# A change to a kernel

A Trainium2 kernel in raw Bass. Each change is traced through the code before it is run; then its result is given, and at the end why.

## The inputs

From the reference program:

~~~python
D_MODEL = 1024
BATCH = 1
SEQ = 256
DEPTH = 1
HEAD_DIM = 64
N_HEADS_A = 8
N_KV_A = 2
GQA_GROUP = N_HEADS_A // N_KV_A
N_HEADS_B = 8
WIDTH_A = N_HEADS_A * HEAD_DIM
WIDTH_B = N_HEADS_B * HEAD_DIM
KV_WIDTH_A = N_KV_A * HEAD_DIM
IN_WIDTH = WIDTH_A + 2 * KV_WIDTH_A + 3 * WIDTH_B
D_FF = 2816
CONV_WIDTH = 3
GRID_W = 64
ROPE_THETA = 10000.0
ROPE_AXIS_DIM = HEAD_DIM // 2
Q_BLOCK = 128
DIL_BLOCK = 64
DILATED_PATTERNS = ((128, 1), (512, 4), (2048, 16))
NORM_EPS = 1e-6
NEG_INF = -1e30
DEPTH_2 = 2
CTX_LEN = 256
ATT_HEADS = 8
ATT_HEAD_DIM = 64
ATT_QK_DIM = ATT_HEADS * 2 * ATT_HEAD_DIM
ATT_V_DIM = ATT_HEADS * 2 * ATT_HEAD_DIM
ROPE_BASE = 10000.0
ROPE_PAIRS = ATT_HEAD_DIM // 4
SSD_D_INNER = 2 * D_MODEL
SSD_HEAD_DIM = 64
SSD_HEADS = SSD_D_INNER // SSD_HEAD_DIM
SSD_GROUPS = 8
SSD_STATE = 128
SSD_CONV = 5
SSD_CHUNK = 128
SSD_CONV_DIM = SSD_D_INNER + 2 * SSD_GROUPS * SSD_STATE
D_FF_2 = 4 * D_MODEL
N_BRANCH = 2
N_MOD = 6
_drawn_inputs = setup_inputs
def setup_inputs(seed=0):
    out = dict(first_inputs(seed))
    for name, value in second_inputs(seed + 1).items():
        if name != "x":
            out[name + "_2"] = value
    return out
def setup_inputs(seed=0):
    import zlib
    import numpy as np
    out = dict(_drawn_inputs(seed))
    spreads = {}
    factors = {'conv_b': 4.52,
     'norm_mix_g_2': 4.553,
     'conv_b_2': 8.0,
     'ssd_d_2': 8.0,
     'ssd_norm_g_2': 7.683,
     'lambda_q1_2': 4.79,
     'lambda_k1_2': 8.0,
     'lambda_q2_2': 8.0,
     'lambda_k2_2': 8.0,
     'attn_subln_g_2': 8.0}
    for name, (base, spread) in spreads.items():
        noise = np.random.default_rng([zlib.crc32(name.encode()), seed]).standard_normal(out[name].shape)
        drawn = base * np.exp(spread * noise) if base else spread * noise
        out[name] = __import__('jax').numpy.asarray(drawn.astype(out[name].dtype))
    for name, factor in factors.items():
        out[name] = (out[name] * factor).astype(out[name].dtype)
    return out
~~~

## The kernel

This version passes the check below. Parts that the changes do not touch are left out, as marked.

~~~python
from contextlib import ExitStack, contextmanager
import numpy as np
import concourse.bass as bass
from concourse import mybir
F32 = mybir.dt.float32
F32R = mybir.dt.float32r
ALU = mybir.AluOpType
ACT = mybir.ActivationFunctionType
AX = mybir.AxisListType
P = 128
SEQ = 256
T = 2 * SEQ
# ... lines 13 to 15 left out
TT = T // P
HD = 64
# ... lines 18 to 23 left out
GROUPS = 8
GH = 4
GW = GH * HD
# ... lines 27 to 66 left out
class Counts:
    def __init__(self, eng):
        self.eng, self.n, self.i, self.per = eng, {}, None, {}
    def skip(self, sem, k=1):
        self.n[sem.name] = self.n.get(sem.name, 0) + k
    def value(self, sem):
        n = self.n.get(sem.name, 0)
        if self.i is not None and self.per.get(sem.name):
            return self.i * self.per[sem.name] + n
        return n
    def made(self, sem, k=1):
        self.skip(sem, k)
        return sem, k
    def need(self, sem, k=1):
        self.skip(sem, k)
        return sem, self.value(sem)
# ... lines 83 to 96 left out
def two_blocks(nc, a, const, out):
    with ExitStack() as ctx:
        def sb(name, shape):
            return ctx.enter_context(nc.sbuf_tensor(name, shape, F32))
        def sem(name):
            return ctx.enter_context(nc.semaphore(name))
        PS = ctx.enter_context(nc.psum_tensor("PS", [P, 8, 512], F32))
        n_const = const.shape[1]
        K = sb("constants", [P, n_const])
        AT, n_work = {}, 0
        with ExitStack() as plain:
            def work(name, *shape):
# ... lines 109 to 111 left out
                return plain.enter_context(nc.sbuf_tensor(name, [P, *shape], F32))
# ... lines 113 to 115 left out
            big1 = work("big1", 8192)
            big2 = work("big2", 8192)
            mid_v = work("mid_v", 4096)
            mid_o = work("mid_o", 4096)
            mid_a = work("mid_a", 4096)
        R = ctx.enter_context(nc.sbuf_tensor("rounded", [P, n_work], F32R))
        def view(buf, at, *dims):
            n = int(np.prod(dims))
            flat = buf[:, at:at + n]
            if len(dims) == 1:
                return flat
            if len(dims) == 2:
                return flat.rearrange("p (a b) -> p a b", a=dims[0])
            return flat.rearrange("p (a b c) -> p a b c", a=dims[0], b=dims[1])
        ident, heads, ones, turn1, turn2, t_gt, t_lt, t_le, t_ge = (
# ... lines 131 to 184 left out
        by_head = sb("by_head", [P, TT, 7 * SSD_HEADS])
        dt, dta, wst = (by_head[:, :, n * 64:(n + 1) * 64] for n in range(3))
        of_group = sb("of_group", [P, TT, 7, GH])
        edec = sb("edec", [P, TT, 192])
        rms = ctanh_b[:, :]
        xin = view(mid_o, 0, TT, D)
        const_loaded, tables_loaded, x_loaded, vec_loaded, small_loaded = map(
# ... lines 192 to 205 left out
        squares, mean_sq, rms_ready, scaled = map(sem, ("squares", "mean_sq", "rms_ready", "scaled"))
        vec_ready, lam_sum, lam_exp, cond_tanh, cond_ready, mods_ready = map(
            sem, ("vec_ready", "lam_sum", "lam_exp", "cond_tanh", "cond_ready", "mods_ready"))
        head_sq, head_ms, head_rms, head_normed, rot_ready, rot_done = map(
            sem, ("head_sq", "head_ms", "head_rms", "head_normed", "rot_ready", "rot_done"))
        s_ready, max_ready, p_ready, a_ready, t_ready, at_ready, o_ready, o_done = map(
            sem, ("s_ready", "max_ready", "p_ready", "a_ready", "t_ready", "at_ready", "o_ready", "o_done"))
        y_squared, y_summed, tok_rms, tok_scaled = map(sem, ("y_squared", "y_summed", "tok_rms", "tok_scaled"))
        conv_mid, taps_done, gate_act = map(sem, ("conv_mid", "taps_done", "gate_act"))
# ... lines 215 to 220 stand in the diff
        xw_ready, xd_ready, st_ready, hin_ready, y_ready, y_done = map(
            sem, ("xw_ready", "xd_ready", "st_ready", "hin_ready", "y_ready", "y_done"))
        split_ready = sem("split_ready")
        round_ready = sem("round_ready")
# ... lines 225 to 229 left out
        relu_ready, squared = map(sem, ("relu_ready", "squared"))
        gated, out_ready, stored = map(sem, ("gated", "out_ready", "stored"))
        slab_loaded, slab_freed, slab_used, first_slab, up_slabs = [], [], [], {}, []
        def part_of_slab(at, n, kt, width):
            return view(R, at[n % len(at)], kt, width)
        def lo_slab(s, kt, width):
            return view(R, AT["ring"] + s * SLAB, kt, width)
# ... lines 237 to 248 left out
        raw1 = view(big1, 0, 14, SEQ)
        sq1 = view(big2, 0, 14, SEQ)
        v1 = view(mid_v, 0, LT, 640)
        rot1 = view(big1, 14 * SEQ, 3, 2 * SEQ)
# ... lines 253 to 255 left out
        qT = [view(big1, 0, KT, T), view(big1, 0, KT, SEQ)]
        kT = view(big1, KT * T, KT, T)
        v2 = view(mid_v, 0, TT, D)
        rot2 = edec[:, :, :].rearrange("p t n -> p (t n)")[:, 0:2 * SEQ].rearrange("p (a b) -> p a b", a=2)
        mod_rows = rot2
        o2 = view(mid_o, 0, TT, D)
# ... lines 262 to 265 left out
        yg = view(big2, 0, TT, SSD_IN)
        junk = view(mid_v, 0, SSD_IN)
# ... lines 268 to 271 left out
        y_diag = view(K, 9 * P, TT, P)
        def slabs_at(*names):
            return [AT[name] + n * SLAB for name in names for n in range(2)]
        mix_at = [slabs_at("big2"), [AT["mid_a"] + SLAB, AT["big1"] + SLAB] + slabs_at("big2")]
        first_q = [slabs_at("mid_v"), [AT["mid_a"] + SLAB, AT["mid_a"]]]
        gate_at = [slabs_at("big2"), [AT["big1"] + 2 * SLAB, AT["big1"] + 3 * SLAB] + slabs_at("big2")]
        mlp_at = [slabs_at("mid_o"), slabs_at("mid_a") + [AT["mid_o"] + SLAB, AT["mid_o"]]]
        first_mlp = [[AT["big1"] + 2 * SLAB, AT["big1"] + 3 * SLAB], mlp_at[1][0:2]]
        out_sq = [view(big1, 0, KT, T), view(mid_v, SLAB, KT, SEQ)]
        h_hi, h_lo = view(R, AT["mid_o"], KT, T), view(R, AT["big2"] + KT * T, KT, T)
        def by_layer(name, tiles_n, at=0):
            return [view(R, AT[name] + at, tiles_n, T), view(R, AT[name] + at, tiles_n, SEQ)]
        att_hi, att_lo = by_layer("big1", KT), by_layer("big1", KT, KT * T)
        y_hi = by_layer("big1", YT)
        def y_lo(l, f):
            cols = T if l == 0 else SEQ
            return view(R, (AT["mid_v"] if f < KT else AT["mid_a"]) + f % KT * cols, cols)
        hs_hi, hs_lo = view(R, AT["mid_o"], KT, T), view(R, AT["hT"], KT, T)
        def half_hi(s):
            return AT["ring"] + s * SLAB + SLAB // 2
        def group_hi(s, q):
            return half_hi(s) if q < 2 else AT["xT"] + (q - 2) * SLAB
        back = [view(mid_o, 0, KT, T), view(mid_o, 0, KT, SEQ)]
        merged_hi, merged_lo = by_layer("hT", KT), by_layer("mid_o", KT)
        hm_hi = [view(R, AT["mid_v"], KT, T), view(R, AT["mid_v"], KT, SEQ)]
        hm_lo = view(R, AT["hT"], KT, T)
        ffn_hi, ffn_lo = view(R, AT["big1"], FFT, SEQ), view(R, AT["big2"] + 8 * SEQ, FFT, SEQ)
        up_at = slabs_at("mid_o") + [AT["mid_a"]]
        up_rest_at = [AT["mid_a"] + SLAB, AT["mid_v"] + SLAB, AT["big1"] + 3 * SLAB]
        down_at = slabs_at("mid_a", "mid_o")
        hid_hi, hid_lo = ([view(R, AT[big], YT, T), view(R, AT[big], HIDT, SEQ)] for big in ("big1", "big2"))
        chans = [[view(mid_a, 4 * T * (n ^ l), 4, T) for n in range(2)] for l in range(LAYERS)]
        at = 9 * P
        ctanh = [K[:, at:at + T], ctanh_b[:, :]]
        sz = [view(big1, 7168, TT, GW), view(K, at + 4 * SEQ, TT, GW)]
        xtok = view(big1, 0, TT, GW)
# ... lines 308 to 322 stand in the diff
            return range(TT) if l == 0 else range(LT)
        F_STATES = [2, 3, 0]
        B_STATES = [3, 2, 1]
        HF = {3: 0, 0: 1, 1: 2}
        HB = {2: 3, 1: 4, 0: 5}
        def units2(l):
            return [(h, q) for h in range(HEADS) for q in range(TT if l == 0 else LT)]
        UNITS1 = [(kind, hp, q) for kind in "AB" for hp in range(4) for q in range(LT)]
        EARLY, LATE = 12, 12
        def spread(units, first, count):
            at = {}
            for n in range(count):
                at[n * units // count] = first + n
# ... lines 336 to 339 left out
        def _(sp):
# ... lines 341 to 352 left out
            sp.dma_start(xin[:, LT:TT, :], a["ctx_2"][0].rearrange("(t p) d -> p t d", p=P)).then_inc(x_loaded, 16)
# ... lines 354 to 359 left out
            def load(parts, tiles_after):
                s = len(done) % SLOTS
                freed(len(done))
                for dst, src in parts(s):
                    sp.dma_start(dst, src).then_inc(slot_loaded[s], 16)
                booked((tile_ready, total[0] + tiles_after), len(parts(s)))
# ... lines 366 to 375 left out
            def slabs(n, kt, width, src, tiles_done, body=SLOTS, parts=None):
                parts = parts or (lambda s, j: [(slot(s, kt, width), src(j))])
                turns = n // body
                first = body if turns >= 3 else n
                for j in range(first):
                    load(lambda s: parts(s, j), tiles_done(j + 1))
                if turns >= 3:
                    slope = tiles_done(2 * body) - tiles_done(body)
                    s0 = len(done) - body
                    with sp.Fori(1, turns) as i:
                        for q in range(body):
                            s = (s0 + q) % SLOTS
                            sp.wait_ge(tile_ready, i * slope + (total[0] + tiles_done(body + q - SLOTS + 1) - slope))
                            for dst, part in parts(s, i * body + q):
                                sp.dma_start(dst, part).then_inc(slot_loaded[s], 16)
                    for j in range(body, body * turns):
                        booked((tile_ready, total[0] + tiles_done(j + 1)), len(parts(0, 0)))
                    for j in range(body * turns, n):
                        load(lambda s: parts(s, j), tiles_done(j + 1))
# ... lines 395 to 398 left out
            slabs(1, KT, 256, None, lambda j: 2 * j, parts=lambda s, j: [
# ... lines 400 to 484 left out
        def _(pe):
# ... lines 486 to 535 left out
            def to_features(n, rhs, cols, freed, kt=KT, width=256, halves=1, loads=1, body=None,
# ... lines 537 to 561 left out
                def side_by_side():
# ... lines 563 to 566 left out
                    parts = []
# ... lines 568 to 745 left out
            for l in range(LAYERS):
# ... lines 747 to 774 left out
                def outputs2(u):
                    h, q = units[u]
                    k0, nt = (0, TT) if q < LT else (LT, LT)
# ... lines 778 to 789 left out
                for u in range(n_u + 1):
                    if u + 2 < n_u:
                        scores2(u + 2)
                    if u < n_u:
                        turn_weights(u, TT if units[u][1] < LT else LT)
# ... lines 795 to 800 left out
                to_tokens(1, 64, TT, dve_freed)
# ... lines 802 to 807 left out
                def decay_sums(n):
# ... lines 809 to 813 left out
                    for m, lhs, r0, w in ((0, t_gt, 0, 32), (32, t_le, 0, 32), (64, t_lt, 32, 32), (96, t_ge, 32, 32),
                                          (128, ones, 0, 64)):
                        mm = pe.matmul(PS[:, 4 + t, m:m + w], lhs, dta[:, t, r0:r0 + w], start=True, stop=True)
# ... lines 817 to 820 left out
                ny = len(y_chunks(l))
                nz = ny // 2
# ... lines 823 to 826 left out
                def product(n, parts=range(2)):
# ... lines 828 to 830 left out
                    if parts[0] == 0:
# ... lines 832 to 837 left out
                    w_hi, w_lo = view(R, group_hi(s, q), KT, width), lo_slab(s, KT, width)
                    if n < 4:
                        m, cols = (P, q_cols) if n == 3 else (0, T)
                        for k in range(KT):
                            for w, x in ((w_hi, hs_hi), (w_hi, hs_lo), (w_lo, hs_hi)):
                                mm = pe.matmul(PS[:, b, 0:cols], w[:, k, m:m + P], x[:, k, 0:cols], start=(k == 0 and x is hs_hi and w is w_hi),
                                               stop=(k == KT - 1 and w is w_lo))
                    else:
                        for t in parts:
                            t0 = (2 * (n - 4) + t) * P
                            for k in range(KT):
                                for w, x in ((w_hi, hs_hi), (w_hi, hs_lo), (w_lo, hs_hi)):
                                    mm = pe.matmul(PS[:, b, t * GW:(t + 1) * GW], x[:, k, t0:t0 + P], w[:, k, :],
                                                   start=(k == 0 and x is hs_hi and w is w_hi),
                                                   stop=(k == KT - 1 and w is w_lo))
                    if n < 4 or parts[-1] == 1:
                        mm.then_inc(*c.made(tile_ready))
                def turn_group(p, first):
                    pe.wait_ge(*c.need(chan_ready, 2))
                    if not first:
# ... lines 858 to 865 left out
                    for t in range(TT):
                        mm = pe.transpose(PS[:, 5, t * P:(t + 1) * P], ch[:, 2, t * P:(t + 1) * P], ident)
                    mm.then_inc(*c.made(tok_turned))
                    pe.wait_ge(*c.need(chan_ready))
                    for t in range(ny):
                        mm = pe.matmul(PS[:, 6, t * P:(t + 1) * P], ch[:, 2, t * P:(t + 1) * P], ch[:, 3, t * P:(t + 1) * P],
# ... lines 872 to 883 stand in the diff
                    pe.wait_ge(*c.need(xw_ready, 6))
                    for n, t in enumerate(F_STATES + B_STATES):
                        mm = pe.matmul(PS[:, 3 + n // 2, (n % 2) * GW:(n % 2 + 1) * GW], btok[:, t, :], xw[:, n, :],
                                       start=True, stop=True)
                    mm.then_inc(*c.made(st_ready))
                def chunk(t, p):
                    pe.wait_ge(*c.need(m_ready))
                    if t == 0:
                        pe.wait_ge(*c.need(hin_ready, 2 * GH))
                    else:
                        pe.wait_ge(*c.need(y_done))
                    for r in range(GH):
                        pe.matmul(PS[:, 3 + t % 2, r * HD:(r + 1) * HD], ex[:, t % 2, r * P:(r + 1) * P],
                                  xtok[:, t, r * HD:(r + 1) * HD], start=True, stop=True)
                    for d, hs in enumerate((HF, HB)):
                        if t in hs:
                            mm = pe.matmul(PS[:, 5, d * GW:(d + 1) * GW], chans[l][p][:, 3, t * P:(t + 1) * P],
                                           hin[:, hs[t], :], start=True, stop=True)
                    mm.then_inc(*c.made(y_ready))
# ... lines 903 to 911 stand in the diff
                    chunk(0, p)
                    if ny > 2:
                        seg(2)
                    if products:
                        product(3)
                    if ny > 2:
                        chunk(1, p)
                        seg(3)
# ... lines 920 to 925 left out
                    chunk(ny - 1, p)
                    if products:
                        product(last, range(1, 2))
                        if next_one:
                            product(0)
                for n in range(4 + nz):
                    product(n)
# ... lines 933 to 939 stand in the diff
                with c.loop(GROUPS // 2 - 2, [(q, 2 * k) for q, k in counted]):
                    turn_of(1)
                    turn_of(0)
                turn_of(1)
                turn_of(0, next_one=False)
                def skip_gate(j, rows=range(KT)):
                    s, b = (s0 + j) % SLOTS, j % 3
                    if rows[0] == 0:
                        c.skip(slot_loaded[s], 16)
                        pe.wait_ge(*c.need(split_ready))
                        if j >= 3:
                            pe.wait_ge(*c.need(act_freed))
                        elif freed_before[j]:
                            pe.wait_ge(*c.need(dve_freed, freed_before[j]))
                    w_hi, w_lo = view(R, half_hi(s), KT, P), lo_slab(s, KT, P)
                    for k in rows:
                        for w, x in ((w_hi, hs_hi), (w_hi, hs_lo), (w_lo, hs_hi)):
                            mm = pe.matmul(PS[:, b, 0:q_cols], w[:, k, :], x[:, k, 0:q_cols],
                                           start=(k == 0 and x is hs_hi and w is w_hi), stop=(k == KT - 1 and w is w_lo))
                    if rows[-1] == KT - 1:
                        mm.then_inc(*c.made(tile_ready))
# ... lines 961 to 968 stand in the diff
                    chunk(0, 1)
                    seg(2)
                    skip_gate(3)
                    chunk(1, 1)
                    seg(3)
                    skip_gate(4)
                    chunk(2, 1)
                    skip_gate(5, range(KT // 2))
                    chunk(3, 1)
                    skip_gate(5, range(KT // 2, KT))
                else:
                    skip_gate(3)
                    chunk(0, 1)
                    skip_gate(4)
                    chunk(1, 1)
                    skip_gate(5)
                pe.wait_ge(*c.need(y_done))
                slab[0] += 4 * GROUPS + KT
                tile[0] += (4 + nz) * GROUPS + KT
                def turn_scaled(f):
# ... lines 989 to 991 left out
                    for t in range(ny):
# ... lines 993 to 995 left out
                pe.wait_ge(*c.need(tok_scaled, ny))
# ... lines 997 to 999 left out
                skip_gate(6)
                skip_gate(7)
# ... lines 1002 to 1006 left out
                to_features(4, lambda k: merged_hi[l][:, k, :], q_cols, dve_freed, rest=lambda k: merged_lo[l][:, k, :],
                            hi_at=gate_at[l], row_ready=rows(), aside=2, after=one_behind(out_sq[l], q_cols, first=2))
# ... lines 1009 to 1030 left out
        def _(act):
# ... lines 1032 to 1048 left out
            def root(cols):
                act.wait_ge(*c.need(mean_sq))
                act.activation(PS[:, 4, 0:cols], PS[:, 4, 0:cols], ACT.Sqrt, scale=1.0 / D, bias=eps[:, 0:1])\
# ... lines 1052 to 1057 left out
            def round_first(slabs, n, at):
                act.wait_ge(*slab_loaded[slabs[n]])
                act.activation(view(R, at[n], SLAB), ring[:, slabs[n] % SLOTS, :], ACT.Copy).then_inc(*c.made(round_ready))
            def unload(dst, cols, func=ACT.Copy, scale=1.0):
# ... lines 1062 to 1064 left out
                act.activation(dst, PS[:, b:b + 1, 0:cols], func, scale=scale).then_inc(*c.made(act_freed))
# ... lines 1066 to 1082 left out
            def turned_to(dst, n, gain=None, freed=turned_freed):
# ... lines 1084 to 1086 left out
                if gain is None:
                    act.activation(dst, PS[:, b, 0:n], ACT.Copy).then_inc(*c.made(freed))
                else:
                    act.activation(dst, PS[:, b, 0:n], ACT.Copy, scale=gain).then_inc(*c.made(freed))
# ... lines 1091 to 1100 left out
            for e, name in enumerate(("c_2", "c_ctx_2")):
                act.activation(craw[:, :, e], V[:, rows[name]:rows[name] + KT], ACT.Copy).then_inc(*c.made(act_step))
            act.wait_ge(*c.sofar(act_step))
            act.activation(ctan[:, :, :], craw[:, :, :], ACT.Tanh, scale=0.5).then_inc(*c.made(cond_tanh))
# ... lines 1105 to 1107 left out
            def unload_head(j):
# ... lines 1109 to 1112 left out
                act.activation(raw1[:, j, :], PS[:, b, 0:SEQ], ACT.Copy).then_inc(*c.made(act_freed))
            def head_roots(n):
                act.wait_ge(*c.need(head_ms))
                act.activation(sq1[:, 2 * n:2 * n + 2, :], PS[:, 4 + n % 4, :].rearrange("p (a b) -> p a b", a=2), ACT.Sqrt,
                               scale=1.0 / HD, bias=eps[:, 0:1]).then_inc(*c.made(head_rms))
# ... lines 1118 to 1142 left out
            def weightsT(u, n):
# ... lines 1144 to 1146 left out
                act.activation(amatT[:, u % 2, 0:n], PS[:, 6, 0:n], ACT.Copy).then_inc(*c.made(at_ready))
# ... lines 1148 to 1174 left out
            for k in range(KT):
                act.wait_ge(*c.need(scaled))
                act.activation(hm_hi[1][:, k, :], PS[:, 5 + k % 3, 0:SEQ], ACT.Copy).then_inc(*c.made(hi_ready))
# ... lines 1178 to 1200 left out
            for l in range(LAYERS):
                halves = 2 if l == 0 else 1
                q_cols = halves * SEQ
                ny = len(y_chunks(l))
# ... lines 1205 to 1284 left out
                act.activation(stat[:, 224:224 + ny * HEADS], stat[:, 192:192 + ny * HEADS], ACT.Sqrt, scale=1.0 / P,
# ... lines 1286 to 1289 left out
                c.skip(tok_scaled, ny)
                passed(TT)
                c.skip(dve_freed, TT)
# ... lines 1293 to 1295 left out
                def round_of_group(g, q):
                    s, words = (s0 + q) % SLOTS, SLAB // 2 if q < 2 else SLAB
                    loaded, at = slab_loaded[s0 + q]
                    act.wait_ge(loaded, g * (32 if q == 2 else 16) + at)
                    act.activation(view(R, group_hi(s, q), words), ring[:, s, 0:words], ACT.Copy).then_inc(*c.made(round_ready))
# ... lines 1301 to 1303 left out
                act.activation(dtx[2][:, :, :], dtx[1][:, :, :], ACT.Exp, scale=-1.0).then_inc(*c.made(dt_exp))
                for k in range(KT // 2):
                    act.activation(hs_hi[:, k, :], hT[:, k, :], ACT.Copy).then_inc(*c.made(hi_ready))
                act.wait_ge(*c.need(dt_one))
                act.activation(dtx[4][:, :, :], dtx[3][:, :, :], ACT.Ln).then_inc(*c.made(dt_ln))
                for k in range(KT // 2, KT):
                    act.activation(hs_hi[:, k, :], hT[:, k, :], ACT.Copy).then_inc(*c.made(hi_ready))
                act.wait_ge(*c.sofar(put_aside))
                for q in range(2):
                    round_of_group(0, q)
                for t in range(TT):
                    if t == TT - 1:
                        round_of_group(0, 2)
# ... lines 1317 to 1328 left out
                nz = ny // 2
# ... lines 1330 to 1334 left out
                def middle(g, p, j):
                    act.wait_ge(*c.need(tile_ready))
                    st, off = (2, j) if j < 2 else (1, 16 + 8 * (j - 2))
                    cols = cols_of(j)
                    act.activation(chans[l][p][:, j, 0:cols], PS[:, j % 3, 0:cols], ACT.Identity, scale=V[:, bass.ds(g * st + (cw + 64 + off), 1)],
                                   bias=V[:, bass.ds(g * st + (cb + off), 1)]).then_inc(*c.made(conv_mid))
                def tanh_of(p, j):
                    cols = cols_of(j)
                    act.wait_ge(*c.need(dve_freed))
                    _, used = c.need(chan_ready)
                    if c.i is not None or used > 0:
                        act.wait_ge(chan_ready, used)
                    act.activation(ctanh[j % 2][:, 0:cols], chans[l][p][:, j, 0:cols], ACT.Tanh).then_inc(*c.made(conv_tanh))
                def gate_of_z(p, b):
                    act.wait_ge(*c.need(tile_ready))
                    act.activation(sz[p][:, 2 * b:2 * b + 2, :], PS[:, (4 + b) % 3, :].rearrange("p (t n) -> p t n", t=2), ACT.Tanh,
                                   scale=0.5).then_inc(*c.made(z_tanh))
                def to_tok(first):
                    if not first:
                        act.wait_ge(*c.need(xd_ready, ny))
                    for n in range(2):
                        act.wait_ge(*c.need(tok_turned))
                        act.activation(xtok[:, 2 * n:2 * n + 2, :], PS[:, 3 + n, :].rearrange("p (t n) -> p t n", t=2), ACT.Copy)\
                            .then_inc(*c.made(tok_ready))
                    act.wait_ge(*c.need(tok_turned))
                    act.activation(btok[:, :, :], PS[:, 5, :].rearrange("p (t n) -> p t n", t=TT), ACT.Copy)\
                        .then_inc(*c.made(tok_ready))
# ... lines 1362 to 1367 stand in the diff
                        act.wait_ge(*c.sofar(act_step))
                        act.wait_ge(*c.sofar(done))
                        act.activation(squares_out, yg[:, t, bass.ds(g * GW, GW)], ACT.Square,
                                       accum_out=stat[:, bass.ds(g + (128 + t * GROUPS), 1)]).then_inc(*c.made(done))
                g0 = first_slab["gs", l]
                def round_of_gate(j):
                    s = (g0 + j) % SLOTS
                    act.wait_ge(*slab_loaded[g0 + j])
                    act.activation(view(R, half_hi(s), SLAB // 2), ring[:, s, 0:SLAB // 2], ACT.Copy).then_inc(*c.made(round_ready))
                def skip_gate(j):
                    act.wait_ge(*c.need(tile_ready))
                    act.activation(gs[:, j, 0:q_cols], PS[:, j % 3, 0:q_cols], ACT.Tanh, scale=0.5).then_inc(*c.made(act_freed))
                def turn_of(g, p, last=None, first=False):
# ... lines 1381 to 1404 stand in the diff
                        tanh_of(1 - p, 2)
                    tanh_of(1 - p, 3)
                    if after:
                        round_of_group(g + 1, 2)
                    else:
                        round_of_gate(2)
                    gate_of_z(1 - p, nz - 1)
                    c.skip(dve_freed, nz)
                    if after:
# ... lines 1414 to 1436 stand in the diff
                    middle(0, 0, j)
                    tanh_of(0, j)
                    if j == 2:
                        for q in range(2):
                            round_of_group(1, q)
                round_of_group(1, 2)
                for b in range(nz):
# ... lines 1444 to 1449 stand in the diff
                    turn_of(g, 1 - g % 2, g - 2)
                last_turn()
                act.activation(spare[:, 0:1], eps[:, 0:1], ACT.Sqrt)
                squares_of(GROUPS - 1, y_squared)
                c.skip(chan_ready, 2)
                c.skip(xd_ready, ny)
                tile[0] += (4 + nz) * GROUPS + KT
                act.wait_ge(*c.need(y_summed))
                act.activation(stat[:, 160:160 + ny], stat[:, 168:168 + ny], ACT.Sqrt, scale=1.0 / SSD_IN, bias=eps[:, 0:1])\
                    .then_inc(*c.made(tok_rms))
                c.skip(tok_scaled, ny)
# ... lines 1461 to 1467 left out
                for j in range(5, KT):
                    skip_gate(j)
# ... lines 1470 to 1473 left out
                for k in range(KT):
# ... lines 1475 to 1477 left out
                    act.activation(merged_hi[l][:, k, :], back[l][:, k, :], ACT.Copy).then_inc(*c.made(hi_ready))
# ... lines 1479 to 1498 left out
                def square(n):
# ... lines 1500 to 1504 left out
                    act.activation(hid_hi[l][:, n:n + 1, :], PS[:, b:b + 1, 0:q_cols], ACT.Copy).then_inc(*c.made(hi_ready))
# ... lines 1506 to 1534 left out
            for b in range(2):
                for t in range(LT):
# ... lines 1537 to 1539 left out
                    act.activation(res[:, t, 512 * b:512 * (b + 1)], PS[:, bk, :], ACT.Copy).then_inc(*c.made(out_ready))
# ... lines 1541 to 1543 left out
        def _(dve):
# ... lines 1545 to 1556 left out
            def bc_mid(ap, n):
                return ap.unsqueeze(1).broadcast_to([P, n, ap.shape[1]])
# ... lines 1559 to 1592 left out
            def rest_of(lo, x, hi):
                dve.wait_ge(*c.need(hi_ready))
                dve.tensor_tensor(lo, x, hi, ALU.subtract).then_inc(*c.made(lo_ready))
# ... lines 1596 to 1770 left out
            for l in range(LAYERS):
                halves = 2 if l == 0 else 1
                q_cols = halves * SEQ
                ny = len(y_chunks(l))
# ... lines 1775 to 1864 left out
                dve.tensor_tensor(dta[:, :, :], dt[:, :, :], bc_mid(neg_a[:, l, :], TT), ALU.mult).then_inc(*c.made(dta_ready))
# ... lines 1866 to 1878 left out
                dve.wait_ge(*c.need(dec_exp, TT))
# ... lines 1880 to 1883 left out
                nz = ny // 2
                cw = rows["conv_w_2"] + l * 160
                def heads_of(buf, t, c0, g, n=HD):
                    return buf[:, t, bass.ds(g * GH + c0, GH)].unsqueeze(2).broadcast_to([P, GH, n])
                def per_head(ap):
                    return ap.rearrange("p (r n) -> p r n", r=GH)
                def taps(g, p, j):
# ... lines 1891 to 1896 left out
                    for n, d in enumerate((-2, -1, 1, 2)):
# ... lines 1898 to 1918 left out
                def masks():
                    dve.wait_ge(*c.need(cb_ready))
                    cbp = PS[:, 6, 0:ny * P].rearrange("p (t l) -> p t l", t=ny)
                    step(dve.tensor_tensor(cb_lo[:, 0:ny, :], cbp, bc_mid(t_le, ny), ALU.mult))
                    dve.tensor_tensor(cb_up[:, 0:ny, :], cbp, bc_mid(t_ge, ny), ALU.mult).then_inc(*c.made(cb_masked))
                    settle(cb_masked)
                def weights(g, t):
                    dve.wait_ge(*c.need(dtu_ready))
                    for r in range(GH):
                        m = dt_up[:, t % 2, r * P:(r + 1) * P]
                        step(dve.scalar_tensor_tensor(out=m, in0=cb_lo[:, t, :], scalar=dt[:, t, g * GH + r:g * GH + r + 1], in1=m,
# ... lines 1930 to 1933 left out
                def starts(g):
                    dve.wait_ge(*c.need(st_ready))
                    st = [PS[:, 3 + n // 2, (n % 2) * GW:(n % 2 + 1) * GW] for n in range(6)]
                    for d in range(2):
                        step(dve.tensor_copy(hin[:, 3 * d, :], st[3 * d]))
                    for n in range(1, 3):
                        settle()
                        for d, order in enumerate((F_STATES, B_STATES)):
                            for r in range(GH):
                                e, m = 128 + 32 * d + g * GH + r, slice(r * HD, (r + 1) * HD)
                                ins = dve.scalar_tensor_tensor(out=hin[:, 3 * d + n, m], in0=hin[:, 3 * d + n - 1, m],
                                                               scalar=edec[:, order[n], e:e + 1], in1=st[3 * d + n][:, m],
                                                               op0=ALU.mult, op1=ALU.add)
                                if n == 2:
                                    ins.then_inc(*c.made(hin_ready))
                                else:
                                    step(ins)
                def outputs(g, p, t):
                    dve.wait_ge(*c.need(y_ready))
                    dve.wait_ge(*c.need(xd_ready))
                    step(dve.tensor_tensor(ys, PS[:, 3 + t % 2, 0:GW], xd[:, t % 2, :], ALU.add))
                    for d, hs in enumerate((HF, HB)):
                        if t in hs:
                            settle()
                            for r in range(GH):
                                e, m = 32 + 64 * d + g * GH + r, slice(r * HD, (r + 1) * HD)
                                step(dve.scalar_tensor_tensor(out=ys[:, m], in0=PS[:, 5, d * GW + r * HD:d * GW + (r + 1) * HD],
# ... lines 1961 to 1963 left out
                    dve.scalar_tensor_tensor(out=yg[:, t, bass.ds(g * GW, GW)], in0=ys, scalar=0.5, in1=sz[p][:, t, :],
                                             op0=ALU.mult, op1=ALU.mult).then_inc(*c.made(y_done))
                    settle(y_done)
                def turn_of(g, p, products=True):
                    nxt = g + 1
                    masks()
                    if products:
                        taps(nxt, 1 - p, 0)
# ... lines 1972 to 1979 stand in the diff
                    if products:
                        silu(1 - p, 1)
                        taps(nxt, 1 - p, 2)
                    if ny > 2:
# ... lines 1984 to 1996 left out
                    else:
                        if products:
                            taps(nxt, 1 - p, 3)
                        outputs(g, p, 1)
                        if products:
# ... lines 2002 to 2007 stand in the diff
                for b in range(nz):
                    gate_of_z(0, b)
                for g in range(GROUPS - 1):
                    turn_of(g, g % 2)
                turn_of(GROUPS - 1, 1, products=False)
                tile[0] += (4 + nz) * GROUPS
                dve.wait_ge(*c.need(y_squared, ny))
                dve.reduce_sum(stat[:, 168:168 + ny], stat[:, 128:128 + ny * GROUPS].rearrange("p (t g) -> p t g", t=ny), AX.X)\
                    .then_inc(*c.made(y_summed))
                dve.wait_ge(*c.need(tok_rms))
                step(dve.reciprocal(stat[:, 192:192 + ny], stat[:, 160:160 + ny]))
                settle()
                for t in range(ny):
# ... lines 2021 to 2048 left out
                def rest_of_mlp(k):
                    dve.wait_ge(*c.need(hi_ready, halves))
                    for e in range(halves):
                        r = slice(e * SEQ, (e + 1) * SEQ)
                        dve.scalar_tensor_tensor(out=hm_lo[:, k, r], in0=PS[:, 5 + k % 3, r], scalar=mod[:, 24 + k, e:e + 1],
                                                 in1=hm_hi[l][:, k, r], op0=ALU.add, op1=ALU.subtract)\
# ... lines 2055 to 2061 left out
                def rest_of_hidden(n, b):
                    dve.wait_ge(*c.need(hi_ready))
                    dve.tensor_tensor(hid_lo[l][:, n, :], PS[:, b, 0:q_cols], hid_hi[l][:, n, :], ALU.subtract)\
# ... lines 2065 to 2085 left out
        def _(pool):
# ... lines 2087 to 2092 left out
            def bc_mid(ap, n):
                return ap.unsqueeze(1).broadcast_to([P, n, ap.shape[1]])
            def heads_of(t, kind, n):
                return of_group[:, t, kind, :].unsqueeze(2).broadcast_to([P, GH, n])
            def per_head(ap):
                return ap.rearrange("p (r n) -> p r n", r=GH)
            for l in range(LAYERS):
                for n, name in enumerate(("lambda_q1_2", "lambda_k1_2", "lambda_q2_2", "lambda_k2_2")):
                    pool.dma_start(lam_in[:, l, n, :], a[name][l:l + 1, :].broadcast_to([P, HD])).then_inc(small_loaded, 16)
                for n, name in enumerate(("dt_bias_f_2", "dt_bias_b_2", "a_log_f_2", "a_log_b_2", "ssd_d_2")):
# ... lines 2103 to 2107 left out
            def rest_in_place(s, hi_at, lo_at, size):
                raw, hi, lo = ring[:, s, :], view(R, hi_at, size), view(R, lo_at, size)
                for r in in_pieces(size):
                    ins = pool.tensor_tensor(lo[:, r], raw[:, r], hi[:, r], ALU.subtract)
                ins.then_inc(*c.made(split_ready))
            def rests(slabs, at, body=SLOTS, size=SLAB, lo_at=None):
                with c.loop(len(slabs) // body, [(round_ready, body), (split_ready, body)]):
                    for q in range(body):
                        s = slabs[q] % SLOTS
                        pool.wait_ge(*c.need(round_ready))
                        lo = lo_at[q] if lo_at else AT["ring"] + s * SLAB
                        rest_in_place(s, at[q % len(at)], lo, size)
            def split(slabs, hi_at):
                def one(q, i, slope, free_slope):
# ... lines 2122 to 2127 left out
                    raw, hi = ring[:, s, :], view(R, hi_at[n % 2], SLAB)
# ... lines 2129 to 2132 left out
                    rest_in_place(s, hi_at[n % 2], AT["ring"] + s * SLAB, SLAB)
# ... lines 2134 to 2144 left out
            def first_rests(slabs, at):
                for n, hi_at in enumerate(at):
                    pool.wait_ge(*c.need(round_ready))
                    rest_in_place(slabs[n] % SLOTS, hi_at, AT["ring"] + slabs[n] % SLOTS * SLAB, SLAB)
# ... lines 2149 to 2152 left out
            for l in range(LAYERS):
                ny = len(y_chunks(l))
# ... lines 2155 to 2171 left out
                def rest_of_group(q):
                    s, words = (s0 + q) % SLOTS, SLAB // 2 if q < 2 else SLAB
                    pool.wait_ge(*c.need(round_ready))
                    rest_in_place(s, group_hi(s, q), AT["ring"] + s * SLAB, words)
# ... lines 2176 to 2181 left out
                def rest_of_gate(j):
                    s = (s0 + j) % SLOTS
                    pool.wait_ge(*c.need(round_ready))
                    rest_in_place(s, half_hi(s), AT["ring"] + s * SLAB, SLAB // 2)
                def group(g, first=False):
                    nxt, after = g + 1 < GROUPS, g + 2 < GROUPS
                    pool.tensor_copy(of_group[:, :, :, :].rearrange("p t k r -> p (t k) r"),
# ... lines 2189 to 2201 stand in the diff
                        pool.tensor_tensor(per_head(dt_up[:, t % 2, :]), bc_mid(cb_up[:, t, :], GH), heads_of(t, 1, P),
                                           ALU.mult).then_inc(*c.made(dtu_ready))
                    def skip_of(t):
                        if t >= 2:
                            pool.wait_ge(*c.need(y_done))
# ... lines 2207 to 2214 stand in the diff
                        rest_of_gate(2)
                    pool.wait_ge(*c.need(tok_ready, 3))
                    for n, t in enumerate(F_STATES + B_STATES):
                        pool.tensor_tensor(per_head(xw[:, n, :]), per_head(xtok[:, t, :]), heads_of(t, 4 + n // 3, HD),
                                           ALU.mult).then_inc(*c.made(xw_ready))
# ... lines 2220 to 2227 stand in the diff
                        rest_of_group(3)
                    else:
                        rest_of_gate(3)
                    for t in range(2):
# ... lines 2232 to 2235 left out
                        if t + 2 < ny:
# ... lines 2237 to 2239 left out
                        if t + 2 < ny:
                            skip_of(t + 2)
                    if not nxt:
                        for j in range(6, KT):
                            rest_of_gate(j)
                    c.skip(m_ready, 2)
                    c.skip(y_done, 2)
# ... lines 2247 to 2253 stand in the diff
                    split_slabs.extend([s0, s0 + 1])
                    split(range(s0 + 2, s0 + 4), gate_at[l])
                    split(range(s0 + 4, s0 + KT), gate_at[l])
                    split(range(s0 + KT, s0 + KT + 4), gate_at[l])
# ... lines 2258 to 2293 left out
~~~

## The check

Each version is built for the chip and then run in the instruction-level simulator with its race detector on. The run must end, and the outputs must be finite and agree with the reference within bounds. A version can fail by a data race, a semaphore race, a deadlock, NaN or inf, wrong values, a read of memory that it has not written, or a refusal by the build. The simulator fills memory that was never written with NaN and refuses most reads of bytes that still belong to an earlier tile.

## Change 1, to the kernel above

~~~diff
--- before.py
+++ after.py
@@ -215,6 +215,7 @@
         dt_abs, dt_exp, dt_one, dt_ln, dta_ready, dec_ready, dec_exp = map(
             sem, ("dt_abs", "dt_exp", "dt_one", "dt_ln", "dta_ready", "dec_ready", "dec_exp"))
         conv_tanh, chan_ready, z_tanh = map(sem, ("conv_tanh", "chan_ready", "z_tanh"))
+        dta_rounded, dta_split = map(sem, ("dta_rounded", "dta_split"))
         tok_turned, tok_ready, cb_ready, cb_masked, seg_in, seg_ready, e_ready, dtu_ready, m_ready = map(
             sem, ("tok_turned", "tok_ready", "cb_ready", "cb_masked", "seg_in", "seg_ready", "e_ready",
                   "dtu_ready", "m_ready"))
@@ -308,15 +309,15 @@
         btok = view(big1, 1024, TT, P)
         cb_lo = view(big1, 1536, TT, P)
         cb_up = view(big1, 2048, TT, P)
-        seg_f = view(big1, 2560, 2, GH, P)
-        seg_b = view(big1, 3584, 2, GH, P)
+        seg_parts = [[view(R, AT["big1"] + 2560 + (2 * d + n) * GH * P, GH * P) for n in range(2)] for d in range(2)]
+        dta_hi = view(R, AT["big1"] + 2560, TT, 64)
+        dta_parts = [view(mid_v, 3328, TT, 64), view(big1, 5632, TT, 64)]
+        tri = [view(R, AT["big1"] + 5888 + n * P, P) for n in range(2)]
         ex = view(big1, 4608, 2, GH * P)
-        dt_lo = view(big1, 5632, GH, P)
         dt_up = view(big1, 6144, 2, GH * P)
         xw = view(mid_v, 0, 6, GW)
         hin = view(mid_v, 1536, 6, GW)
         ys = view(mid_v, 3072, GW)
-        yi = view(mid_v, 3328, GW)
         xd = view(mid_v, 3584, 2, GW)
         dtx = [view(big2, KT * T + n * 256, TT, 2 * SSD_HEADS) for n in range(6)]
         def y_chunks(l):
@@ -872,12 +873,13 @@
                                        start=True, stop=True)
                     mm.then_inc(*c.made(cb_ready))
                 def seg(t):
-                    pe.wait_ge(*c.need(seg_in, 2))
+                    pe.wait_ge(*c.need(seg_in, 4 * GH))
                     if t == 1:
                         pe.wait_ge(*c.need(cb_masked))
-                    for lhs, rhs in ((t_gt, seg_f), (t_lt, seg_b)):
-                        mm = pe.matmul(PS[:, 7 - t % 2, :], lhs, rhs[:, t % 2, :, :].rearrange("p r l -> p (r l)"),
-                                       start=lhs is t_gt, stop=lhs is t_lt)
+                    for lhs, parts in zip(tri, seg_parts):
+                        for part in parts:
+                            mm = pe.matmul(PS[:, 7 - t % 2, :], lhs, part, start=part is seg_parts[0][0],
+                                           stop=part is seg_parts[1][1])
                     mm.then_inc(*c.made(seg_ready))
                 def states():
                     pe.wait_ge(*c.need(tok_ready, 3))
@@ -903,9 +905,9 @@
                 def turn_of(p, products=True, first=False, next_one=True):
                     turn_group(p, first)
                     seg(0)
-                    seg(1)
                     if products:
                         product(1)
+                    seg(1)
                     states()
                     if products:
                         product(2)
@@ -933,7 +935,7 @@
                 product(0)
                 turn_of(0, first=True)
                 counted = [(tile_ready, 4 + nz), (dve_freed, 4 + nz), (chan_ready, 4), (tok_turned, 3),
-                           (cb_ready, 1), (seg_in, 2 * ny), (cb_masked, 1), (seg_ready, ny), (tok_ready, 3),
+                           (cb_ready, 1), (seg_in, 4 * GH * ny), (cb_masked, 1), (seg_ready, ny), (tok_ready, 3),
                            (xw_ready, 6), (st_ready, 1), (m_ready, ny), (hin_ready, 2 * GH), (y_done, ny),
                            (y_ready, ny), (split_ready, 4)]
                 counted += [(slot_loaded[(s0 + q) % SLOTS], 32 if q == 2 else 16) for q in range(4)]
@@ -961,8 +963,8 @@
                 turn_group(1, False)
                 skip_gate(0)
                 seg(0)
+                skip_gate(1)
                 seg(1)
-                skip_gate(1)
                 states()
                 skip_gate(2)
                 if ny > 2:
@@ -1362,6 +1364,13 @@
                 def decays(t):
                     act.wait_ge(*c.need(seg_ready))
                     act.activation(PS[:, 7 - t % 2, :], PS[:, 7 - t % 2, :], ACT.Exp).then_inc(*c.made(e_ready))
+                def segments(g, t):
+                    for d, mask in enumerate((t_le, t_ge)):
+                        for r in range(GH):
+                            h = 32 * d + g * GH + r
+                            for n in range(2):
+                                act.activation(seg_parts[d][n][:, r * P:(r + 1) * P], mask, ACT.Copy,
+                                               scale=dta_parts[n][:, t, h:h + 1]).then_inc(*c.made(seg_in))
                 def squares_of(g, done=act_step):
                     for t in range(ny):
                         act.wait_ge(*c.need(y_done))
@@ -1381,24 +1390,32 @@
                     after = g + 1 < GROUPS
                     to_tok(first)
                     decays(0)
+                    segments(g - 1, 1)
+                    tanh_of(1 - p, 0)
+                    middle(g, 1 - p, 1)
                     decays(1)
-                    tanh_of(1 - p, 0)
+                    round_of_group(g, 3)
+                    if ny > 2:
+                        segments(g - 1, 2)
+                    else:
+                        segments(g, 0)
                     if not first:
                         squares_of(last)
-                    middle(g, 1 - p, 1)
-                    round_of_group(g, 3)
                     middle(g, 1 - p, 2)
                     for q in range(2):
                         if after:
                             round_of_group(g + 1, q)
                         else:
                             round_of_gate(q)
+                    if ny > 2:
+                        decays(2)
                     tanh_of(1 - p, 1)
                     if ny > 2:
-                        decays(2)
+                        segments(g - 1, 3)
                         tanh_of(1 - p, 2)
                         middle(g, 1 - p, 3)
                         decays(3)
+                        segments(g, 0)
                         gate_of_z(1 - p, 0)
                     else:
                         middle(g, 1 - p, 3)
@@ -1414,23 +1431,30 @@
                         middle(g + 1, p, 0)
                 def last_turn():
                     to_tok(False)
+                    round_of_gate(3)
                     decays(0)
-                    decays(1)
-                    round_of_gate(3)
-                    squares_of(GROUPS - 2)
+                    segments(GROUPS - 1, 1)
                     skip_gate(0)
                     round_of_gate(4)
                     skip_gate(1)
+                    decays(1)
+                    if ny > 2:
+                        segments(GROUPS - 1, 2)
+                    squares_of(GROUPS - 2)
                     round_of_gate(5)
                     skip_gate(2)
                     if ny > 2:
                         decays(2)
+                        segments(GROUPS - 1, 3)
                     skip_gate(3)
                     round_of_gate(6)
                     if ny > 2:
                         decays(3)
                     skip_gate(4)
                     round_of_gate(7)
+                act.activation(dta_hi, dta, ACT.Copy).then_inc(*c.made(dta_rounded))
+                for n, t in enumerate((t_gt, t_lt)):
+                    act.activation(tri[n], t, ACT.Copy).then_inc(*c.made(dta_rounded))
                 round_of_group(0, 3)
                 act.wait_ge(*c.sofar(half_aside[0]))
                 for j in range(4):
@@ -1444,6 +1468,8 @@
                     gate_of_z(0, b)
                 c.skip(dve_freed, nz)
                 act.wait_ge(*c.sofar(half_aside[1]))
+                act.wait_ge(*c.need(dta_split, 2))
+                segments(0, 0)
                 middle(1, 1, 0)
                 turn_of(1, 0, first=True)
                 for g in range(2, GROUPS):
@@ -1972,8 +1998,8 @@
                     weights(g, 0)
                     if products:
                         silu(1 - p, 0)
+                    starts(g)
                     weights(g, 1)
-                    starts(g)
                     if products:
                         taps(nxt, 1 - p, 1)
                     outputs(g, p, 0)
@@ -2002,6 +2028,9 @@
                             silu(1 - p, 2)
                             silu(1 - p, 3)
                             gate_of_z(1 - p, 0)
+                dve.wait_ge(*c.need(dta_rounded, 3))
+                dve.tensor_copy(dta_parts[0], dta_hi).then_inc(*c.made(dta_split))
+                dve.tensor_tensor(dta_parts[1], dta, dta_hi, ALU.subtract).then_inc(*c.made(dta_split))
                 for j in range(4):
                     taps(0, 0, j)
                     silu(0, j)
@@ -2189,13 +2218,6 @@
                                      by_head[:, :, :].rearrange("p t (k n) -> p (t k) n", k=7)[:, :, bass.ds(g * GH, GH)])\
                         .then_inc(*c.made(pool_step))
                     pool.wait_ge(*c.sofar(pool_step))
-                    def seg(t):
-                        if t >= 2 or not first:
-                            pool.wait_ge(*c.need(seg_ready))
-                        pool.tensor_tensor(seg_f[:, t % 2, :, :], bc_mid(t_le, GH), heads_of(t, 2, P), ALU.mult)\
-                            .then_inc(*c.made(seg_in))
-                        pool.tensor_tensor(seg_b[:, t % 2, :, :], bc_mid(t_ge, GH), heads_of(t, 3, P), ALU.mult)\
-                            .then_inc(*c.made(seg_in))
                     def dtu(t):
                         if t >= 2:
                             pool.wait_ge(*c.need(m_ready))
@@ -2207,8 +2229,6 @@
                         pool.tensor_tensor(per_head(xd[:, t % 2, :]), per_head(xtok[:, t, :]),
                                            heads_of(t, 6, HD),
                                            ALU.mult).then_inc(*c.made(xd_ready))
-                    seg(0)
-                    seg(1)
                     if nxt:
                         rest_of_group(2)
                     else:
@@ -2220,8 +2240,6 @@
                     pool.wait_ge(*c.need(cb_masked))
                     dtu(0)
                     dtu(1)
-                    for t in range(2, ny):
-                        seg(t)
                     skip_of(0)
                     skip_of(1)
                     if nxt:
@@ -2247,7 +2265,6 @@
                     pool.wait_ge(*c.sofar(xd_ready))
                 for g in range(GROUPS):
                     group(g, first=g == 0)
-                c.skip(seg_ready, 2)
                 s0 = first_slab["ssd_o", l]
                 if l == 0:
                     first_rests(range(s0, s0 + 2), gate_at[l])
~~~

### Trace

1. The hunks, in order.
- New semaphores `dta_rounded`, `dta_split`.
- `seg_f`, `seg_b`, `dt_lo`, `yi` go. New: `seg_parts` (four F32R views of 512 words, big1 2560..4608), `dta_hi` (F32R, big1 2560..2816), `dta_parts[0]` (F32, mid_v 3328..3584), `dta_parts[1]` (F32, big1 5632..5888), `tri` (F32R, big1 5888..6144).
- PE `seg(t)`: waits 16 `seg_in`, four matmuls into bank `7 - t % 2`.
- PE `turn_of`: `seg(1)` moves after `product(1)`.
- `counted`: `seg_in` becomes 16·ny.
- PE last turn: `skip_gate(1)` before `seg(1)`.
- ScalarE `segments(g, t)` is new, 16 activations.
- ScalarE `turn_of` and `last_turn` reordered, `segments` calls added.
- ScalarE writes `dta_hi` and `tri`, then waits `dta_split` before `segments(0, 0)`.
- DVE `starts(g)` before `weights(g, 1)`.
- DVE writes `dta_parts`.
- Pool `seg`, its calls and `c.skip(seg_ready, 2)` go.

2. Layout. TT = 512/128 = 4 and GH·P = 512. `seg_parts` ends at 4608, where `ex` starts. `dta_parts[1]` and `tri` fill the old `dt_lo` range up to 6144, where `dt_up` starts. `dta_parts[0]` fills the old `yi` range up to `xd` at 3584. The largest `h` is 32 + 7·4 + 3 = 63, inside 64. No allocation grows.

3. Operands. All four matmuls pair F32R `tri` with F32R parts, 512 output columns, one bank. `start` is set only on `seg_parts[0][0]`, `stop` only on `seg_parts[1][1]`. `scale` is an F32 [128,1] pointer, the form of `scale=gain` in `turned_to`. DVE reading F32R as second input matches `rest_of`. `tensor_copy` from F32R to F32 has no printed precedent, and the Trainium skill does not say whether it builds.

4. Values. A 0/1 mask times the rounded part is exact after rounding, and mask times the remainder loses only a second rounding. `tri` holds 0/1. Column `32*d + g*GH + r` matches kinds 2 and 3 of `by_head`, columns 64+ and 96+, which are `dta`. The sums agree to small error.

5. Counts. For ny = 4, ScalarE issues `segments(0,0)`, then per turn (g-1,1), (g-1,2), (g-1,3), (g,0) for g = 1..7, then three in `last_turn`: 1 + 28 + 3 = 32 calls, against 8·4 `seg` calls. For ny = 2: 1 + 14 + 1 = 16 against 16. `dta_rounded` 3 against 3, `dta_split` 2 against 2. The counts balance.

6. Single buffer `seg_parts`: does `segments` overwrite while PE still reads? Each call follows a `decays(t)` whose `wait_ge(seg_ready)` marks the preceding `seg` complete: (g-1,1) after `decays(0)`, (g-1,2) or (g,0) after `decays(1)`, (g-1,3) after `decays(2)`, (g,0) after `decays(3)`. PE reads after `seg_in` reaches 16, 32, 48 and on. `segments(0,0)` overwrites `dta_hi` after the wait on `dta_split` = 2, so both DVE reads are complete. These close.

7. The read of `dta` by ScalarE. `decay_sums` on PE reads `dta`, and ScalarE's decay exponentials precede the new copy; those lines (809-813, 1317-1328) are left out.

8. Is the space free when first written? `tri` and `dta_hi` are written before `act.wait_ge(*c.sofar(half_aside[0]))`. big1 4096..8192 held `kT` earlier. What `half_aside` guards is left out.

9. The removed Pool block. `seg(t)` carried `pool.wait_ge(seg_ready)` for every t except the first group's 0 and 1. After `seg(3)` Pool knew PE had finished `seg(1)` of this group; after `seg(1)` of group g it knew `seg(3)` of g-1 was done. Later Pool writes:
- `xw` follows `tok_ready` of this group; ScalarE `to_tok` follows `tok_turned`, which PE issues after the previous `states`, and matmuls complete in program order per the Trainium skill's TensorE page.
- `dtu(0)` follows `cb_masked`, which DVE makes after the previous group's work; PE's `cb_ready` follows the previous chunks. The `settle` calls order it.
- `skip_of(0)` writes `xd` after `cb_masked`, which follows the last `outputs` and `settle(y_done)`.
- The copy into `of_group` at group start is Pool against Pool; a `pool.wait_ge(*c.sofar(xd_ready))` sits near line 2247, its placement only partly printed.
No printed write loses its guard.

10. Bank reuse. `seg(2)` writes bank 7 after `chunk(0)`, which waits `m_ready` from `weights(g,0)`, the reader of the exponentials. `seg(3)` follows `chunk(1)` likewise. `seg(1)` on bank 6 keeps its `cb_masked` wait. These lines close it.

11. Deadlock, ny = 4, first turn. PE: `seg(0)`, `product(1)`, `seg(1)`, `states`, `product(2)`, `chunk(0)`, `seg(2)`, `product(3)`, `chunk(1)`, `seg(3)`.
- ScalarE `decays(0)`, `segments(0,1)`, then `tanh_of(1-p,0)` needs DVE `taps(nxt,·,0)`, which follows `masks` and needs `middle(·,0)`, already issued. It passes.
- `middle(·,1)` needs `product(1)`, now before `seg(1)`. `decays(1)` needs `seg(1)`, fed. Passes.
- `middle(·,2)` needs `product(2)`, after `states`, which needs Pool `xw`; Pool first runs `rest_of_group(2)`, whose rounding came before this turn. If `product(2)` waits on DVE freeing, those lines are left out, and the banks involved were freed earlier.
- DVE: `weights(0)`, `silu(0)`, `starts`, `weights(1)`, `taps(1)`, `outputs(0)`. `starts` needs `states`, which needs `seg(1)` issued; ScalarE supplies that before needing DVE beyond `taps(0)`.
- `decays(2)` needs `seg(2)`, after `chunk(0)`, which needs `m_ready` and `hin_ready`, both earlier on DVE; `segments(·,2)` is already issued.
- `tanh_of(1)` needs `taps(1)`, after `weights(1)`, needing `decays(1)`. Passes.
- `product(3)` needs `rest_of_group(3)`; ScalarE `round_of_group(g,3)` came early, Pool reaches it after `skip_of(1)`.
- `middle(·,3)` needs `product(3)`; `decays(3)` needs `seg(3)`, fed by `segments(·,3)`, after `chunk(1)`. No cycle.

12. Last turn. PE: `skip_gate(0)`, `seg(0)`, `skip_gate(1)`, `seg(1)`. ScalarE `skip_gate(1)` precedes `decays(1)`, matching. `round_of_gate(4)` and `(5)` wait on slab loads, whose slots free on `tile_ready` of earlier gates, made by PE before `seg(1)`. The `round_ready` order 3, 4, 5, 6, 7 is unchanged. No cycle appears.

13. The in-place Exp and bank collisions. `decays` touches bank 7 or 6 only after `seg_ready`; DVE reads it after `e_ready`. Moving `decays(2)` earlier stays behind its own wait.

14. Second layer. `tri`, `dta_hi`, `dta_parts` are rewritten per layer, long after the earlier readers. DVE writes `dta_parts[0]` into mid_v, which held `v2`; attention outputs finished before the dt projection on PE, and `dta_rounded` follows that through `dta`. The two DVE writes touch different bytes and only share a read.

15. Weighing. The counts balance, the single buffer is guarded, and no cycle was found. The riskiest printed access is `segments` overwriting `seg_parts`, closed by `act.wait_ge(*c.need(seg_ready))` in the preceding `decays`, and for the first call by the wait on `dta_split`. The open points are the early writes of step 8, a possible race, and the F32R copy of step 3, a possible refusal; neither is shown by printed lines. The forecast is a pass.

Verdict before the run: it passes the check (chance of passing: 62 in 100).

### Result

The version passed the check. It also gave the right result on a Trainium2 chip.

## Why change 1 passed

A near version read memory that it had not written, or went out of bounds:

~~~text
RuntimeError: Attempt to read data for sbuf tensor mid_v (id: 12) accessed memory that's potentially conflicting with
  - rounded (line 121, 
~~~

From that version to this one:

~~~diff
--- before.py
+++ after.py
@@ -311,5 +311,5 @@
         cb_up = view(big1, 2048, TT, P)
         seg_parts = [[view(R, AT["big1"] + 2560 + (2 * d + n) * GH * P, GH * P) for n in range(2)] for d in range(2)]
-        dta_hi, dta_lo = view(R, AT["mid_v"] + 3328, TT, 64), view(R, AT["big1"] + 5632, TT, 64)
+        dta_hi = view(R, AT["big1"] + 2560, TT, 64)
         dta_parts = [view(mid_v, 3328, TT, 64), view(big1, 5632, TT, 64)]
         tri = [view(R, AT["big1"] + 5888 + n * P, P) for n in range(2)]
@@ -1469,5 +1469,5 @@
                 c.skip(dve_freed, nz)
                 act.wait_ge(*c.sofar(half_aside[1]))
-                act.wait_ge(*c.need(dta_split))
+                act.wait_ge(*c.need(dta_split, 2))
                 segments(0, 0)
                 middle(1, 1, 0)
@@ -2030,5 +2030,6 @@
                             gate_of_z(1 - p, 0)
                 dve.wait_ge(*c.need(dta_rounded, 3))
-                dve.tensor_tensor(dta_lo, dta, dta_hi, ALU.subtract).then_inc(*c.made(dta_split))
+                dve.tensor_copy(dta_parts[0], dta_hi).then_inc(*c.made(dta_split))
+                dve.tensor_tensor(dta_parts[1], dta, dta_hi, ALU.subtract).then_inc(*c.made(dta_split))
                 for j in range(4):
                     taps(0, 0, j)
~~~

The weakest place is the scale operand of `segments`, `scale=dta_parts[n][:, t, h:h + 1]`, which reads under the plain names `mid_v` and `big1`. Here DVE writes those bytes under those names first: `dve.tensor_copy(dta_parts[0], dta_hi)` fills `mid_v` 3328..3584 and the subtract fills `big1` 5632..5888. ScalarE then passes `act.wait_ge(*c.need(dta_split, 2))` before `segments(0, 0)`. That wait also keeps the first write of `seg_parts` (`big1` 2560 on) behind both DVE reads of `dta_hi` at 2560..2816.

In the near version `dta_hi` was `view(R, AT["mid_v"] + 3328, TT, 64)`. ScalarE wrote those 256 words through `R`, the tensor `rounded`, and nothing wrote them as `mid_v` after that. The message names the two tensors, a read of `mid_v` conflicting with `rounded`, but no instruction; the reader is likely the first activation of `segments(0, 0)`, with `dta_parts[0]` as scale. `dta_lo` against `dta_parts[1]` had the same mismatch in `big1`, which the run likely never reached.

The rule comes from the message and the check: the simulator refuses most reads under one tensor name of bytes last written under another. The near version on a chip is not run; its write was ordered before the read through `dta_rounded` and `dta_split`. This version gave the right result on a chip.

The trace in hindsight. The forecast was right. Step 6 decided it, with the wait on `dta_split` = 2 and the `seg_ready` wait in each preceding `decays`. The trace listed DVE's writes of `dta_parts` but never tested that writer and reader use the same tensor name, which is what the near version broke. One point of step 11 is false: `product(3)` does not use the slab of `rest_of_group(3)`. It reads columns 128 to 256 (`m` = `P`) of slab 2, which it shares with `product(2)`. Slabs 0 and 1 are half slabs, and the `z` products take a whole 256-wide slab. That slab is slab 3, because `product(2)` and `product(3)` read the two halves of slab 2. The slip does not change the verdict. Steps 7 and 8, the `of_group` point of step 9, the reader of the exponentials in steps 10 and 13, the `product(2)` point of step 11, and the slot freeing of step 12 rested on left-out lines. The result settles both open doubts: the F32R to F32 `tensor_copy` builds and ran right on a chip, and the race detector reported nothing for the early writes of `tri` and `dta_hi`.

To carry over. Where two tensors alias the same SBUF bytes, as `rounded` and the plain buffers do here, check for each new operand that the last write before its first read used the same tensor name. When a staging view sits inside a buffer that is reused, check that the wait counts every reader of it.
